# A change to a kernel

A Trainium2 kernel in raw Bass. Each change is traced through the code before it is run; then its result is given, and at the end why.

## The inputs

From the reference program:

~~~python
D_MODEL = 1024
BATCH = 1
SEQ = 1024
DEPTH = 1
ATT_HEADS = 16
ATT_KV_HEADS = 4
ATT_HEAD_DIM = D_MODEL // ATT_HEADS
ATT_WIDTH = ATT_HEADS * ATT_HEAD_DIM
ATT_KV_WIDTH = ATT_KV_HEADS * ATT_HEAD_DIM
WINDOW = 128
BLOCK = WINDOW
ROPE_THETA = 10000.0
M_HEADS = 4
M_HEAD_DIM = D_MODEL // M_HEADS
M_WIDTH = M_HEADS * M_HEAD_DIM
M_CHUNK = 64
CONV_WIDTH = 4
EPS = 1e-6
POS_OFFSET_MAX = 1024
IN_SPLITS = (ATT_WIDTH, ATT_KV_WIDTH, ATT_KV_WIDTH, ATT_WIDTH,
             M_WIDTH, M_WIDTH, M_WIDTH, M_WIDTH, M_WIDTH,
             M_HEADS, M_HEADS,
             D_MODEL, D_MODEL)
IN_WIDTH = sum(IN_SPLITS)
kernel_name = 'hybrid_swa_sink_mlstm_gated_adaln'
_drawn_inputs = setup_inputs
def setup_inputs(seed: int = 0) -> dict:
    key = jax.random.key(seed)
    ks = jax.random.split(key, 20)
    D = D_MODEL
    nrm = lambda k, shape, fan_in: jax.random.normal(k, shape, jnp.float32) * (fan_in ** -0.5)
    x = jax.random.normal(ks[0], (BATCH, SEQ, D), jnp.float32)
    c = jax.random.normal(ks[1], (BATCH, D), jnp.float32)
    offset = jax.random.randint(ks[2], (BATCH, 1), 0, POS_OFFSET_MAX, dtype=jnp.int32)
    positions = (offset + jnp.arange(SEQ, dtype=jnp.int32)[None, :]).astype(jnp.int32)
    w_ada = nrm(ks[3], (DEPTH, D, 3 * D), D)
    b_ada = 0.01 * jax.random.normal(ks[4], (DEPTH, 3 * D), jnp.float32)
    norm_w = 1.0 + 0.02 * jax.random.normal(ks[5], (DEPTH, D), jnp.float32)
    w_in = nrm(ks[6], (DEPTH, D, IN_WIDTH), D)
    b_i = 0.1 * jax.random.normal(ks[7], (DEPTH, M_HEADS), jnp.float32)
    b_f = jnp.linspace(3.0, 6.0, M_HEADS, dtype=jnp.float32)[None, :] + 0.1 * jax.random.normal(ks[8], (DEPTH, M_HEADS), jnp.float32)
    b_if = jnp.concatenate([b_i, b_f], axis=-1)
    att_sinks = 0.5 * jax.random.normal(ks[9], (DEPTH, ATT_HEADS), jnp.float32)
    conv_q = nrm(ks[10], (DEPTH, CONV_WIDTH, M_WIDTH), CONV_WIDTH)
    conv_k = nrm(ks[11], (DEPTH, CONV_WIDTH, M_WIDTH), CONV_WIDTH)
    m_norm_w = 1.0 + 0.02 * jax.random.normal(ks[12], (DEPTH, M_WIDTH), jnp.float32)
    w_att_branch = nrm(ks[13], (DEPTH, ATT_WIDTH, D), ATT_WIDTH)
    w_m_branch = nrm(ks[14], (DEPTH, M_WIDTH, D), M_WIDTH)
    w_out = nrm(ks[15], (DEPTH, D, D), D)
    final_norm_w = 1.0 + 0.02 * jax.random.normal(ks[16], (D,), jnp.float32)
    return {'x': x, 'c': c, 'positions': positions, 'w_ada': w_ada, 'b_ada': b_ada, 'norm_w': norm_w,
            'w_in': w_in, 'b_if': b_if, 'att_sinks': att_sinks, 'conv_q': conv_q, 'conv_k': conv_k,
            'm_norm_w': m_norm_w, 'w_att_branch': w_att_branch, 'w_m_branch': w_m_branch,
            'w_out': w_out, 'final_norm_w': final_norm_w}
def setup_inputs(seed=0):
    import zlib
    import numpy as np
    out = dict(_drawn_inputs(seed))
    spreads = {}
    factors = {'b_ada': 8.0,
     'norm_w': 7.333,
     'att_sinks': 200.0,
     'conv_q': 2.944,
     'conv_k': 2.836,
     'm_norm_w': 130.304,
     'final_norm_w': 24.875}
    for name, (base, spread) in spreads.items():
        noise = np.random.default_rng([zlib.crc32(name.encode()), seed]).standard_normal(out[name].shape)
        drawn = base * np.exp(spread * noise) if base else spread * noise
        out[name] = __import__('jax').numpy.asarray(drawn.astype(out[name].dtype))
    for name, factor in factors.items():
        out[name] = (out[name] * factor).astype(out[name].dtype)
    return out
~~~

## The kernel

This version passes the check below. Parts that the changes do not touch are left out, as marked.

~~~python
from contextlib import ExitStack
import numpy as np
import concourse.bass as bass
from concourse import mybir
F32 = mybir.dt.float32
F32R = mybir.dt.float32r
BF16 = mybir.dt.bfloat16
I32 = mybir.dt.int32
ALU = mybir.AluOpType
ACT = mybir.ActivationFunctionType
AX = mybir.AxisListType
P = 128
D = 1024
S = 1024
KT = D // P
NB = S // P
HALF = 512
HD = 64
# ... lines 19 to 27 left out
(AQ, AK, AV, AZ, MQ, MK, MVC, MO, MZ, MI, MF, GA, GM) = np.cumsum(
    [0, 1024, 256, 256, 1024, 1024, 1024, 1024, 1024, 1024, 4, 4, 1024]).tolist()
V_C, V_NW, V_SH, V_SC, V_CQ, V_CK, V_MN, V_N = 0, 8, 16, 24, 32, 64, 96, 104
TWO_PI = 6.283185307179586
PI_A = 6.25
PI_B = 0.033203125
PI_C = TWO_PI - PI_A - PI_B
PI_C1 = float(np.float32(round(PI_C * 2 ** 24) / 2 ** 24))
PI_C2 = PI_C - PI_C1
# ... lines 37 to 43 stand in the diff
def before(table, phase, slot=None):
    total = 0
    for name, n in table.items():
        if name == phase:
            return total
        total += n if slot is None else n[slot]
# ... lines 50 to 53 left out
    C_UNITS.append(("mv", _u))
C_UNITS += [("mo", 0), ("mo", 1), ("mo", 2), ("mo", 3)]
C_LOADS = [(MQ, 0, 0), (MQ + P, 1, 0), (MK, 2, 0), (MK + P, 3, 0), (MZ, 4, 0),
# ... lines 57 to 63 stand in the diff
def build(nc, x, c, positions, w_ada, b_ada, norm_w, w_in, b_if, att_sinks, conv_q, conv_k,
          m_norm_w, w_att, w_m, w_out, final_norm_w, inv_freq, out, row_pack, merged_dram):
    with ExitStack() as ctx:
# ... lines 67 to 69 left out
        def sem(name):
            return ctx.enter_context(nc.semaphore(name))
        def counter(name, start=1):
            s = sem(name)
            counters.append((s, start))
            return s
        def after(eng, s, n):
            eng.wait_ge(s, n + 1)
        ident = sb("ident", [P, P])
        ones = sb("ones", [P, P])
        causal = sb("causal", [P, P])
        vec_rows = sb("vec_rows", [V_N, P])
        vecs = sb("vecs", [P, V_N])
        silu_c = sb("silu_c", [P, KT])
        pos_i = sb("pos_i", [NB, P], I32)
        pos_f = sb("pos_f", [NB, P])
        pos_col = sb("pos_col", [P, NB])
        freq = sb("freq", [P, HD // 2])
# ... lines 88 to 124 left out
        def place(name, shape, dt, offset):
            at[name] = offset
            return nc.alloc_sbuf_tensor_at(name, shape, dt, offset=base + offset)
        K32 = KT * S * 4
        HT, RAW = 0, 2 * K32
        WHI, WLO = RAW + 5 * 4096, RAW + 10 * 4096
        YO = WLO + 5 * 4096
        SCR = YO + K32
        X = SCR + K32
        h_hi = place("h_hi", [P, KT, S], F32R, HT)
        h_lo = place("h_lo", [P, KT, S], F32R, HT + K32)
        raw = place("raw", [P, 5, KT, P], F32, RAW)
        w_hi = place("w_hi", [P, 5, KT, P], F32R, WHI)
        w_lo = place("w_lo", [P, 5, KT, P], F32R, WLO)
# ... lines 139 to 142 left out
        x_in = place("x_in", [P, NB, D], F32, YO)
        xnt = place("xnt", [P, KT, S], F32, SCR)
        cos = place("cos", [P, NB, HD // 2], F32, X)
        sin = place("sin", [P, NB, HD // 2], F32, X + 1024)
        later = place("later", [P, P], BF16, X + 2048)
        turned_old = place("turned_old", [P, P], BF16, X + 2304)
# ... lines 149 to 154 stand in the diff
        row_if, row_e, row_logf, row_b, row_m, row_c = (
            place(name, [P, S], F32, YO + 8192 + 4096 * n)
            for n, name in enumerate(("row_if", "row_e", "row_logf", "row_b", "row_m", "row_c")))
        row_all = place("row_all", [P, S], F32, X + 3072)
        row_keep = row_e
        roped = place("roped", [P, 2, 6, 2, 32], F32, X + 7168)
        ident_r = place("ident_r", [P, P], F32R, X + 10240)
        rot_c = place("rot_c", [P, 10, 32], F32, X + 11264)
        rot_s = place("rot_s", [P, 10, 32], F32, X + 12544)
        q_parts = place("q_parts", [P, 2, 4, 2, HD], F32R, SCR)
# ... lines 165 to 202 left out
        pp = ctx.enter_context(nc.psum_tensor("pp", [P, 8, HALF], F32))
        def bank(b):
            return pp[:, b, :]
        vec_loaded, pos_loaded, small_loaded, gate_row_loaded, dec_loaded = (
            sem("vec_loaded"), sem("pos_loaded"), sem("small_loaded"), sem("gate_row_loaded"), sem("dec_loaded"))
        x_loaded = [sem(f"x_loaded{n}") for n in range(4)]
        mod_loaded = [sem(f"mod_loaded{n}") for n in range(2 * PAIRS)]
        slot_loaded = [sem(f"slot_loaded{s}") for s in range(5)]
        w_gate_loaded = [sem(f"w_gate_loaded{n}") for n in range(2)]
        mix_loaded = [sem(f"mix_loaded{n}") for n in range(2)]
        res_loaded = x_loaded + [sem(f"res_loaded{n}") for n in range(4, NB)]
        fin_loaded = sem("fin_loaded")
        row_stored, out_stored = sem("row_stored"), sem("out_stored")
        mix_stored = [counter(f"mix_stored{n}", 16) for n in range(2)]
        slot_hi = [counter(f"slot_hi{s}") for s in range(5)]
        slot_split = [counter(f"slot_split{s}") for s in range(5)]
        slot_free = [counter(f"slot_free{s}") for s in range(5)]
        bank_full = [counter(f"bank_full{b}") for b in range(2)]
        bank_free = [counter(f"bank_free{b}") for b in range(2)]
        consts_zeroed, consts_ready, gate_slot_zeroed = sem("consts_zeroed"), sem("consts_ready"), sem("gate_slot_zeroed")
        pos_converted, vecs_turned, pos_turned, vecs_ready = sem("pos_converted"), sem("vecs_turned"), sem("pos_turned"), sem("vecs_ready")
        angle_step, sin_ready, half_sin, rope_ready = sem("angle_step"), sem("sin_ready"), sem("half_sin"), sem("rope_ready")
# ... lines 225 to 231 stand in the diff
        x_mod_ready, h_hi_ready, h_lo_ready = sem("x_mod_ready"), sem("h_hi_ready"), sem("h_lo_ready")
        gates_full, gates_out, ident_r_ready = sem("gates_full"), sem("gates_out"), sem("ident_r_ready")
        row_step, row_act, rows_turned, cols_step = sem("row_step"), sem("row_act"), sem("rows_turned"), sem("cols_step")
# ... lines 235 to 243 left out
        y_hi_ready, y_hi_late, y_lo_ready, mix_ready = sem("y_hi_ready"), sem("y_hi_late"), sem("y_lo_ready"), counter("mix_ready")
# ... lines 245 to 256 left out
        y2_hi_ready, y2_lo_ready = sem("y2_hi_ready"), sem("y2_lo_ready")
        merged_ready, g_hi_ready, g_lo_ready = (
            counter("merged_ready"), counter("g_hi_ready"), counter("g_lo_ready"))
        gate_bias_added, gate_spread, gate_ready = sem("gate_bias_added"), sem("gate_spread"), sem("gate_ready")
        res_added, res_squared, o_step, o_rms_done, out_ready = (
            sem("res_added"), sem("res_squared"), sem("o_step"), sem("o_rms_done"), sem("out_ready"))
        def unit(phase, per, i, e):
            return e % 2, before(BANK_USES, phase) + per * i + e // 2
        def use(phase, s, n):
            return before(SLOT_USES, phase, s) + n
# ... lines 267 to 275 left out
        w_in_v = w_in.rearrange("(k p) c -> p k c", p=P)
# ... lines 277 to 280 left out
        x_v = x.rearrange("(n p) d -> p n d", p=P)
        out_v = out.rearrange("(n p) d -> p n d", p=P)
        merged_v = merged_dram.rearrange("(k p) t -> p k t", p=P)
# ... lines 284 to 312 stand in the diff
            def load(src, s, uses):
                after(sp, slot_split[s], uses)
                sp.dma_start(raw[:, s, :, :], src).then_inc(slot_loaded[s], 16)
            for s in range(3, 5):
                load(w_in_v[:, :, AZ + (s - 3) * P:AZ + (s - 2) * P], s, use("A", s, 0))
            with sp.Fori(1, KVH, 1) as i:
                for s in range(2):
                    src = w_in_v[:, :, bass.ds(sp.snap(AQ + s * P + i * 256), P)]
                    load(src, s, use("A", s, 0) + i)
                src_k = w_in_v[:, :, bass.ds(sp.snap(AK + i * HD), HD)]
                src_v = w_in_v[:, :, bass.ds(sp.snap(AV + i * HD), HD)]
                after(sp, slot_split[2], use("A", 2, 0) + i)
                sp.dma_start(raw[:, 2, :, 0:HD], src_k).then_inc(slot_loaded[2], 16)
                sp.dma_start(raw[:, 2, :, HD:P], src_v).then_inc(slot_loaded[2], 16)
# ... lines 327 to 329 left out
            with sp.Fori(0, 4, 1) as i:
                for k in range(2):
# ... lines 332 to 334 left out
                    sp.dma_start(raw[:, 2 * k, :, :], src).then_inc(slot_loaded[2 * k], 16)
                    sp.dma_start(raw[:, 2 * k + 1, :, :], src_w).then_inc(slot_loaded[2 * k + 1], 16)
# ... lines 337 to 358 left out
            sp.dma_start(fin_w[:, :], final_norm_w[None, :].broadcast_to([P, D])).then_inc(fin_loaded, 16)
# ... lines 360 to 371 left out
        def _(pool):
            pool.memset(ident[:, :], 0.0).then_inc(consts_zeroed, 1)
            pool.memset(ones[:, :], 1.0).then_inc(consts_zeroed, 1)
            pool.wait_ge(consts_zeroed, 2)
            pool.affine_select(out=ident[:, :], in_=ident[:, :], compare_op=ALU.not_equal, fill=1.0, base=0,
# ... lines 377 to 383 stand in the diff
            for n in range(NB):
                pool.wait_ge(x_ms_ready, n + 1)
                pool.tensor_tensor(x_rstd[:, n:n + 1], x_ssq[:, n:n + 1], neg_half[:, n:n + 1], ALU.pow).then_inc(x_rstd_ready, 1)
# ... lines 387 to 395 left out
            def split(s, uses, loads, hi=None, lo=None):
                if hi is None:
                    after(pool, slot_free[s], uses)
                hi = w_hi[:, s, :, :] if hi is None else hi
                lo = w_lo[:, s, :, :] if lo is None else lo
                pool.wait_ge(slot_loaded[s], 16 * loads)
                parts = [slice(q * KT // 4, (q + 1) * KT // 4) for q in range(4)]
                for q in parts:
                    ins = pool.tensor_tensor(hi[:, q, :], raw[:, s, q, :], one[:, q, :], ALU.mult)
                ins.then_inc(slot_hi[s], 1)
                after(pool, slot_hi[s], uses + 1)
                for q in parts:
                    ins = pool.tensor_tensor(lo[:, q, :], raw[:, s, q, :], hi[:, q, :].bitcast(F32), ALU.subtract)
# ... lines 409 to 422 stand in the diff
            with pool.Fori(1, KVH, 1) as i:
                for s in range(5):
                    per = 2 if s == 2 else 1
                    split(s, use("A", s, 0) + i, loads("A", s, per) + per * i)
            for s in range(4):
                split(s, use("B", s, 0), loads("B", s, 1))
            after(pool, att_gated, 2 * KVH)
            for k in range(KT):
                pool.tensor_tensor(y_hi[:, k, HALF:S], y[:, k, HALF:S], ones[:, 0:1].broadcast_to([P, HALF]), ALU.mult).then_inc(y_hi_late, 1)
# ... lines 432 to 434 left out
            with pool.Fori(0, MH, 1) as i:
                for n, (_, s, k) in enumerate(C_LOADS):
                    split(s, use("C", s, k) + 2 * i, loads("C", s, k + 1) + 2 * i)
                    if n == C_MASK_AFTER - 1:
                        pool.wait_ge(dec_loaded, 16 * (i + 1))
                        d = dec[:, 0:S].rearrange("p (n t) -> p n t", n=NB)
                        pool.tensor_tensor(d, d, causal[:, None, :].broadcast_to([P, NB, P]), ALU.add).then_inc(mask_added, 1)
# ... lines 442 to 452 left out
        def _(pe):
            def passes(o, lhs, rhs, k, first, last):
                (lh, ll), (rh, rl) = lhs, rhs
                pe.matmul(o, lh, rh, start=first, stop=False)
                pe.matmul(o, lh, rl, start=False, stop=False)
                return pe.matmul(o, ll, rh, start=False, stop=last)
            def feature_unit(phase, per, i, e, s, half, src_hi, src_lo, ready=None):
# ... lines 460 to 467 left out
                ins.then_inc(bank_full[b], 1)
            def token_unit(phase, per, i, e, blk, wh, wl, n_slots):
                b, n = unit(phase, per, i, e)
                after(pe, bank_free[b], n)
                t = slice(blk * P, (blk + 1) * P)
                o = bank(b)[:, 0:n_slots * P].rearrange("p (s c) -> p s c", s=n_slots)
                for k in range(KT):
                    ins = passes(o, (h_hi[:, k, t], h_lo[:, k, t]), (wh[:, :, k, :], wl[:, :, k, :]), k, k == 0, k == KT - 1)
                ins.then_inc(bank_full[b], 1)
# ... lines 477 to 504 stand in the diff
            def turn_mod(f):
                pe.wait_ge(shift_row_out, f + 1)
                pe.wait_ge(scale_row_out, f + 1)
# ... lines 508 to 511 left out
                    pe.wait_ge(mod_row_zeroed, 1)
                for j in range(2):
                    ins = pe.transpose(bank(2)[:, j * P:(j + 1) * P], mod_row[:, j * P:(j + 1) * P], ident[:, :])
                ins.then_inc(mod_turned, 1)
# ... lines 516 to 522 stand in the diff
                        ins = pe.matmul(pp[0:GATE_COLS, 6 + half, :], w[:, 4, k, 0:GATE_COLS],
                                        h[:, k, half * HALF:(half + 1) * HALF], start=first and k == 0, stop=last and k == KT - 1,
# ... lines 525 to 538 stand in the diff
            for q in range(8, 12):
                turn_x(q)
            turn_mod(0)
            for q in range(12, 16):
                turn_x(q)
# ... lines 544 to 558 stand in the diff
                pe.transpose(bank(6)[:, 0:P], roped[:, m % 2, 4:6, :, :], ident[:, :])
            def turn_q(i, m):
                after(pe, q_lo_ready, NB * i + m + 1)
# ... lines 562 to 584 left out
            def weigh_v(i, m):
# ... lines 586 to 588 left out
                for odd in range(2):
                    for old in range(1 if m == 0 else 0, 2):
                        ins = pe.matmul(pp[odd * HD:(odd + 1) * HD, 7, 0:2 * P], v_tok[:, m - 1 + old, :],
                                        prob_t[:, old, odd * 2 * P:(odd + 1) * 2 * P],
                                        start=(old == (1 if m == 0 else 0)), stop=(old == 1), skip_group_check=True)
# ... lines 594 to 601 stand in the diff
                                after(pe, slot_split[s], use("A", s, 1) + i)
                        token_unit("A", 6, i, u, u, w_hi[:, 0:3], w_lo[:, 0:3], 3)
                    else:
                        s = 3 + (u - NB) // 2
                        if u % 2 == 0:
                            after(pe, slot_split[s], use("A", s, 1) + i)
                        feature_unit("A", 6, i, u, s, u % 2, h_hi, h_lo)
                    if u == 0 and before_head is not None:
                        weigh_v(before_head, NB - 1)
# ... lines 611 to 710 left out
            for half in range(2):
# ... lines 712 to 717 left out
                for n in range(NB):
# ... lines 719 to 723 left out
                    t = slice(n * P, (n + 1) * P)
                    for k in range(KT):
                        ins = passes(o, (g_hi[:, k, t], g_lo[:, k, t]), (wh[:, :, k, :], wl[:, :, k, :]), k, k == 0, k == KT - 1)
                    ins.then_inc(bank_full[b], 1)
        @block.scalar
        def _(act):
            def full(phase, per, i, e):
# ... lines 731 to 736 stand in the diff
            for n in range(NB):
                act.wait_ge(x_loaded[n // 2], 16)
                if n:
                    act.wait_ge(x_squared, n)
                act.activation(junk, x_in[:, n, :], ACT.Square, scale=D ** -0.5, accum_out=x_ssq[:, n:n + 1]).then_inc(x_squared, 1)
            def shift_row(f):
                act.wait_ge(mod_rows_full, f + 1)
                act.wait_ge(mod_row_zeroed, 1)
# ... lines 745 to 751 stand in the diff
                act.activation(xnt[:, q % 8, q // 8 * HALF:(q // 8 + 1) * HALF], bank(4 + q % 4), ACT.Copy).then_inc(x_evac, 1)
            for f in range(PAIRS):
                if f:
                    shift_row(f)
# ... lines 756 to 765 stand in the diff
                if n == 0:
                    act.wait_ge(gates_full, 1)
                    act.wait_ge(small_loaded, 16 * 3)
                    for half in range(2):
                        t = slice(half * HALF, (half + 1) * HALF)
# ... lines 771 to 786 left out
            def q_high(i, m):
# ... lines 788 to 790 left out
                act.activation(q_parts[:, m % 2, :, 0, :], roped[:, m % 2, 0:4, :, :].rearrange("p h a d -> p h (a d)"), ACT.Copy).then_inc(q_hi_ready, 1)
            def copy_qk(i, m):
                after(act, qk_turned, NB * i + m + 1)
                after(act, scores_full, NB * i + m)
                act.activation(q_t[:, :, :], bank(2).rearrange("p (g t) -> p g t", g=4), ACT.Copy).then_inc(qk_copied, 1)
                act.activation(k_hi[:, m * P:(m + 1) * P], bank(6)[:, 0:P], ACT.Copy).then_inc(qk_copied, 1)
# ... lines 797 to 803 left out
            def copy_att(i, m):
                after(act, att_full, NB * i + m + 1)
                dst = y[:, bass.ds(2 * i, 2), m * P:(m + 1) * P]
                act.activation(dst, bank(7)[:, 0:2 * P].rearrange("p (a t) -> p a t", a=2), ACT.Copy).then_inc(att_copied, 1)
            def attend(i, first):
                for u in range(14):
# ... lines 810 to 819 left out
                    if 9 <= u <= 12:
# ... lines 821 to 826 left out
                        act.activation(silu_az[:, (e - NB) // 2, half * HALF:(half + 1) * HALF], bank(b), ACT.Silu).then_inc(bank_free[b], 1)
# ... lines 828 to 833 left out
            for k in range(KT):
                act.activation(y_hi[:, k, 0:HALF], y[:, k, 0:HALF], ACT.Copy).then_inc(y_hi_ready, 1)
# ... lines 836 to 853 left out
            with act.Fori(0, MH, 1) as i:
                after(act, head_set, i + 1)
                for e, (kind, n) in enumerate(C_UNITS):
# ... lines 857 to 862 left out
                    if kind in ("mq", "mk"):
# ... lines 864 to 867 left out
                        act.activation(xpad[:, CW - 1 + (n % 2) * HALF:CW - 1 + (n % 2 + 1) * HALF], bank(b), ACT.Copy).then_inc(bank_free[b], 1)
                        if n % 2 and (kind, n) != ("mk", 3):
                            conv_out(i, kind, n)
                    if kind == "mv":
# ... lines 872 to 874 left out
                        act.activation(v_aug[:, n % 2, 0:MD], bank(b)[:, 0:MD], ACT.Copy).then_inc(v_ready, 1)
                        after(act, v_ready, NB * i + n + 1)
                        after(act, k_turned, NB * i + n + 1)
                        act.activation(k_w[:, n % 2, :], bank(2)[:, 0:MD], ACT.Copy, scale=h_cols[:, n, 2:3]).then_inc(k_weighted, 1)
# ... lines 879 to 892 left out
                    if (kind == "mv" and n >= 1) or (kind, n) == ("mo", 0):
                        if m:
# ... lines 895 to 897 left out
                            act.activation(inter[:, :], bank(4)[:, 0:MV], ACT.Copy, scale=h_cols[:, m, 1:2]).then_inc(inter_ready, 1)
# ... lines 899 to 905 left out
            act.dma_start(gate_row[0:1, :], b_ada[None, 2 * D:3 * D]).then_inc(gate_row_loaded, 16)
# ... lines 907 to 919 left out
            for half in range(2):
                t = slice(half * HALF, (half + 1) * HALF)
                for k in range(KT):
                    act.activation(y2_hi[:, k, t], y[:, k, t], ACT.Copy).then_inc(y2_hi_ready, 1)
# ... lines 924 to 927 left out
            with act.Fori(0, 2, 1) as i:
                load_mix(i, 0)
                for s in range(4):
                    for half in range(2):
# ... lines 932 to 936 left out
                        act.activation(dst, merged[:, None, :], ACT.Copy).then_inc(g_hi_ready, 1)
# ... lines 938 to 949 left out
        def _(dve):
            def full(phase, per, i, e):
                b, n = unit(phase, per, i, e)
                after(dve, bank_full[b], n + 1)
# ... lines 954 to 961 stand in the diff
            def norm_x(n):
                dve.wait_ge(x_rstd_ready, n + 1)
                dve.tensor_scalar(x_in[:, n, :], x_in[:, n, :], x_rstd[:, n:n + 1], None, ALU.mult).then_inc(x_normed, 1)
            shape = [P, NB, HD // 2]
# ... lines 966 to 972 stand in the diff
                elif k == 1:
                    dve.wait_ge(angle_step, 1)
                    dve.tensor_scalar(turns[:, :, :], ang[:, :, :], 1.0 / TWO_PI, None, ALU.mult).then_inc(angle_step, 1)
                elif k == 2:
                    dve.wait_ge(angle_step, 2)
                    dve.tensor_copy(turns_i[:, :, :], turns[:, :, :]).then_inc(angle_step, 1)
                elif k == 3:
                    dve.wait_ge(angle_step, 3)
                    dve.tensor_copy(turns[:, :, :], turns_i[:, :, :]).then_inc(angle_step, 1)
                elif k < 8:
                    dve.wait_ge(angle_step, k)
                    dve.scalar_tensor_tensor(out=ang[:, :, :], in0=turns[:, :, :], scalar=-(PI_A, PI_B, PI_C1, PI_C2)[k - 4],
                                             in1=ang[:, :, :], op0=ALU.mult, op1=ALU.add).then_inc(angle_step, 1)
                elif k == 8:
                    dve.wait_ge(angle_step, 8)
                    dve.tensor_scalar(ang[:, :, :], ang[:, :, :], PI_TOP, -PI_TOP, ALU.min, ALU.max).then_inc(angle_step, 1)
            mean_square(0)
            for n in range(NB):
# ... lines 991 to 998 stand in the diff
                dve.wait_ge(mod_row_zeroed, 1)
# ... lines 1000 to 1005 stand in the diff
                dve.tensor_tensor(shift[:, t], turned[:, :, 0], vecs[:, V_SH + 2 * f:V_SH + 2 * f + 2], ALU.add).then_inc(mod_step, 1)
                dve.wait_ge(mod_step, 3 * f + 2)
                dve.scalar_tensor_tensor(out=scale1[:, t], in0=scale_t[:, t], scalar=1.0, in1=vecs[:, V_NW + 2 * f:V_NW + 2 * f + 2],
# ... lines 1009 to 1025 stand in the diff
            dve.wait_ge(sin_ready, 1)
            dve.wait_ge(rope_ready, 2)
            dve.wait_ge(consts_ready, 5)
            def gate_row_step(n):
# ... lines 1030 to 1042 left out
                if n == 9:
                    dve.wait_ge(row_act, 2)
                    dve.scalar_tensor_tensor(out=row_logf[0:4, :], in0=row_if[32:36, :], scalar=0.0, in1=row_e[32:36, :],
                                             op0=ALU.min, op1=ALU.subtract).then_inc(row_step, 1)
                    dve.wait_ge(row_step, 6)
                    dve.tensor_tensor_scan(out=row_b[0:4, :], data0=row_keep[0:4, :], data1=row_logf[0:4, :], initial=0.0,
                                           op0=ALU.mult, op1=ALU.add).then_inc(row_step, 1)
                if n == 10:
                    dve.tensor_tensor_scan(out=row_m[0:4, :], data0=row_logf[0:4, :], data1=row_if[0:4, :], initial=0.0,
                                           op0=ALU.add, op1=ALU.max).then_inc(row_step, 1)
                if n == 11:
                    dve.wait_ge(row_step, 7)
                    dve.tensor_tensor(row_all[0:4, :], row_if[0:4, :], row_b[0:4, :], ALU.subtract).then_inc(row_step, 1)
                    dve.wait_ge(row_step, 8)
                    dve.tensor_tensor(row_c[0:4, :], row_b[0:4, :], row_m[0:4, :], ALU.subtract).then_inc(row_step, 1)
                    dve.tensor_copy(m_prev[:, 1:NB], row_m[0:4, P - 1:S - P:P]).then_inc(row_step, 1)
                if n == 12:
# ... lines 1060 to 1062 left out
                    dve.tensor_tensor(row_all[32:36, :].rearrange("h (n t) -> h n t", n=NB), c3,
                                      m_prev[:, :, None].broadcast_to([4, NB, P]), ALU.add).then_inc(row_step, 1)
                    dve.tensor_tensor(row_all[64:68, :].rearrange("h (n t) -> h n t", n=NB), a3,
                                      c3[:, :, P - 1:P].broadcast_to([4, NB, P]), ALU.add).then_inc(row_step, 1)
            def softmax_max(i, m):
# ... lines 1068 to 1071 left out
                dve.copy_predicated(window(1), later[:, None, :].bitcast(mybir.dt.int16).broadcast_to([P, 4, P]), old).then_inc(window_merged, 1)
                after(dve, window_merged, NB * i + m + 1)
                dve.tensor_reduce(s_max[:, :], window(1), AX.X, ALU.max).then_inc(max_done, 1)
# ... lines 1075 to 1080 left out
                dve.tensor_tensor(sink_d[:, :], neg_m[:, :], h_neg_sink[:, :, :].rearrange("p b a -> p (b a)"),
                                  ALU.subtract).then_inc(neg_m_done, 1)
            def rope(i, m):
# ... lines 1084 to 1089 left out
                dve.tensor_copy(v_tok[:, m, :], bank(b)[:, 5 * HD:6 * HD]).then_inc(v_copied, 1)
                dve.tensor_tensor(rot_c[:, :, :], qk, cos[:, m:m + 1, :].broadcast_to(tab), ALU.mult).then_inc(rope_product, 1)
                dve.tensor_tensor(rot_s[:, :, :], qk, sin[:, m:m + 1, :].broadcast_to(tab), ALU.mult).then_inc(rope_product, 1)
# ... lines 1093 to 1098 left out
                dve.tensor_tensor(r[:, 0:5, 0, :], pc[:, :, 0, :], ps[:, :, 1, :], ALU.subtract).then_inc(bank_free[b], 1)
                dve.tensor_tensor(r[:, 0:5, 1, :], pc[:, :, 1, :], ps[:, :, 0, :], ALU.add).then_inc(rope_done, 1)
# ... lines 1101 to 1103 left out
            def q_low(i, m):
                after(dve, q_hi_ready, NB * i + m + 1)
                dve.tensor_tensor(q_parts[:, m % 2, :, 1, :], roped[:, m % 2, 0:4, :, :].rearrange("p h a d -> p h (a d)"),
                                  q_parts[:, m % 2, :, 0, :].bitcast(F32), ALU.subtract).then_inc(q_lo_ready, 1)
            def k_low(i, m):
                after(dve, qk_copied, 2 * (NB * i + m + 1))
                dve.tensor_tensor(k_lo[:, m * P:(m + 1) * P], bank(6)[:, 0:P], k_hi[:, m * P:(m + 1) * P].bitcast(F32),
                                  ALU.subtract).then_inc(k_lo_ready, 1)
            def normalise(i, m):
                after(dve, exp_done, 5 * (NB * i + m + 1))
                dve.tensor_tensor(p_den[:, :], p_sum[:, :], sink_e[:, :], ALU.add).then_inc(den_step, 1)
# ... lines 1115 to 1119 left out
            def split_window(i, m):
                after(dve, probs_turned, NB * i + m + 1)
                after(dve, att_full, NB * i + m)
                for part, keep in ((0, turned_old), (1, turned_new)):
                    if m or part:
                        dve.tensor_tensor(prob_t[:, part, :].rearrange("p (g t) -> p g t", g=4),
                                          bank(5).rearrange("p (g t) -> p g t", g=4),
                                          keep[:, None, :].broadcast_to([P, 4, P]), ALU.mult).then_inc(prob_t_ready, 1)
# ... lines 1128 to 1162 left out
            for half in range(2):
                t = slice(half * HALF, (half + 1) * HALF)
                for k in range(KT):
                    dve.wait_ge(y_hi_late if half else y_hi_ready, k + 1)
                    dve.tensor_tensor(y_lo[:, k, t], y[:, k, t], y_hi[:, k, t].bitcast(F32), ALU.subtract).then_inc(y_lo_ready, 1)
# ... lines 1168 to 1201 left out
            def numerator(i, n):
# ... lines 1203 to 1205 left out
                else:
                    after(dve, inter_ready, 7 * i + n)
                    dve.tensor_tensor(num[:, n, :], inter[:, :], bank(5)[:, 0:MV], ALU.add).then_inc(num_ready, 1)
                if n < NB - 1:
                    after(dve, kv_full, 7 * i + n + 1)
                    for f in range(2):
                        if n == 0:
                            dve.tensor_copy(state[:, f, :], bank(6 + f)[:, 0:MV]).then_inc(state_ready, 1)
                        else:
                            after(dve, state_ready, 14 * i + 2 * n + f)
                            dve.scalar_tensor_tensor(out=state[:, f, :], in0=state[:, f, :], scalar=dec[:, S + n:S + n + 1],
                                                     in1=bank(6 + f)[:, 0:MV], op0=ALU.mult, op1=ALU.add).then_inc(state_ready, 1)
# ... lines 1218 to 1224 left out
            with dve.Fori(0, MH, 1) as i:
# ... lines 1226 to 1236 left out
                for e, (kind, n) in enumerate(C_UNITS):
                    b, uses = unit("C", 12, i, e)
                    if kind in ("mq", "mk") and n % 2:
# ... lines 1240 to 1244 left out
                        for j in range(CW):
                            if j == 0:
                                dve.tensor_scalar(conv[:, :], xpad[:, 0:S], taps[:, 0, n // 2:n // 2 + 1], None, ALU.mult).then_inc(conv_step, 1)
                            else:
                                after(dve, conv_step, 4 * (4 * i + f) + j)
                                dve.scalar_tensor_tensor(out=conv[:, :], in0=xpad[:, j:j + S], scalar=taps[:, j, n // 2:n // 2 + 1],
                                                         in1=conv[:, :], op0=ALU.mult, op1=ALU.add).then_inc(conv_step, 1)
# ... lines 1252 to 1255 left out
                    if (kind, n) == ("mo", 0):
                        numerator(i, NB - 1)
                        after(dve, h_squared, NB * (i + 1))
                        dve.tensor_scalar(h_ms[:, :], h_ssq[:, :], 1.0 / MD, EPS, ALU.mult, ALU.add).then_inc(h_norm_step, 1)
# ... lines 1260 to 1271 left out
                for q in range(4):
# ... lines 1273 to 1276 left out
                    dve.tensor_tensor(dst, bank(2 + q)[:, None, :], gate_m[:, f:f + 1, half * HALF:(half + 1) * HALF], ALU.mult).then_inc(ym_ready, 1)
# ... lines 1278 to 1280 left out
            with dve.Fori(0, 2, 1) as i:
                for s in range(4):
                    dve.wait_ge(w_gate_loaded[s % 2], 16 * (2 * i + s // 2 + 1))
                    after(dve, gate_sum, 4 * i + s)
                    dve.scalar_tensor_tensor(out=gate_acc[:, :], in0=w_gate[:, s % 2, :], scalar=silu_c[:, bass.ds(4 * i + s, 1)],
                                             in1=gate_acc[:, :], op0=ALU.mult, op1=ALU.add).then_inc(gate_sum, 1)
# ... lines 1287 to 1372 left out
~~~

## The check

Each version is built for the chip and then run in the instruction-level simulator with its race detector on. The run must end, and the outputs must be finite and agree with the reference within bounds. A version can fail by a data race, a semaphore race, a deadlock, NaN or inf, wrong values, a read of memory that it has not written, or a refusal by the build. The simulator fills memory that was never written with NaN and refuses most reads of bytes that still belong to an earlier tile.

## Change 1, to the kernel above

~~~diff
--- before.py
+++ after.py
@@ -37,7 +37,7 @@
 PI_TOP = 3.1415925
 SLOT_USES = {"G": (0, 0, 0, 0, 1), "A": (4,) * 5, "B": (4, 4, 4, 4, 0), "C": (8,) * 5,
              "D1": (2, 2, 2, 0, 2), "D2": (2, 2, 2, 0, 2), "E": (1, 1, 1, 1, 0), "E2": (1, 1, 1, 1, 0)}
-SLOT_DMAS = {"G": (0, 0, 0, 0, 2), "A": (4, 4, 8, 4, 4), "B": (4, 4, 4, 4, 0), "C": (8,) * 5,
+SLOT_DMAS = {"G": (0, 0, 0, 0, 1), "A": (4, 4, 8, 4, 4), "B": (4, 4, 4, 4, 0), "C": (8,) * 5,
              "D1": (2, 2, 2, 0, 2), "D2": (2, 2, 2, 0, 2), "E": (1, 1, 1, 1, 0), "E2": (1, 1, 1, 1, 0)}
 D_SLOTS = (0, 1, 2, 4)
 BANK_USES = {"A": 24, "B": 16, "C": 48, "D1": 8, "D2": 8, "E": 8}
@@ -57,7 +57,6 @@
            (MVC, 0, 1), (MVC + P, 1, 1), (MZ + P, 2, 1), (MO, 3, 1), (MO + P, 4, 1)]
 PAIRS = KT // 2
 GATE_COLS = 64
-EARLY_UNITS = 2
 C_SLOT = {"mq0": (0, 0), "mq1": (1, 0), "mk0": (2, 0), "mk1": (3, 0), "mz0": (4, 0), "mz1": (2, 1),
           "mo0": (3, 1), "mo1": (4, 1)}
 C_MASK_AFTER = 2
@@ -149,6 +148,7 @@
         turned_new = place("turned_new", [P, P], BF16, X + 2560)
         neg_col = place("neg_col", [P, 1], F32, X + 2816)
         mod_row = place("mod_row", [P, 2 * P], F32, X + 3072)
+        gate_raw = place("gate_raw", [P, KT, 8], F32, X + 4096)
         ang = place("ang", [P, NB, HD // 2], F32, X + 11264)
         turns = place("turns", [P, NB, HD // 2], F32, X + 12288)
         turns_i = place("turns_i", [P, NB, HD // 2], I32, X + 13312)
@@ -225,7 +225,7 @@
         pos_copied, sink_negated = sem("pos_copied"), sem("sink_negated")
         x_squared, x_ms_ready, x_rstd_ready, x_normed = (
             sem("x_squared"), sem("x_ms_ready"), sem("x_rstd_ready"), sem("x_normed"))
-        x_turned, x_evac = sem("x_turned"), sem("x_evac")
+        x_turned, x_evac, x_evac_dve = sem("x_turned"), sem("x_evac"), sem("x_evac_dve")
         silu_c_ready, mod_row_zeroed, mod_rows_full, mod_turned, mod_step = (
             sem("silu_c_ready"), sem("mod_row_zeroed"), sem("mod_rows_full"), sem("mod_turned"), sem("mod_step"))
         shift_row_out, scale_row_out = sem("shift_row_out"), sem("scale_row_out")
@@ -284,29 +284,22 @@
         block = ctx.enter_context(nc.Block())
         @block.sync
         def _(sp):
-            for rows, v, n in ((V_C, c, 8), (V_NW, norm_w, 8), (V_SH, b_ada[0:D], 8), (V_SC, b_ada[D:2 * D], 8),
-                               (V_CQ, conv_q, 32), (V_CK, conv_k, 32), (V_MN, m_norm_w, 8)):
-                sp.dma_start(vec_rows[rows:rows + n, :], v.rearrange("(r p) -> r p", p=P)).then_inc(vec_loaded, 16)
-            sp.dma_start(pos_i[:, :], positions.rearrange("(n p) -> n p", p=P)).then_inc(pos_loaded, 16)
             for n in range(4):
                 sp.dma_start(x_in[:, 2 * n:2 * n + 2, :], x_v[:, 2 * n:2 * n + 2, :]).then_inc(x_loaded[n], 16)
-            sp.dma_start(freq[:, :], inv_freq[None, :].broadcast_to([P, HD // 2])).then_inc(pos_loaded, 16)
             def load_mod(f):
                 for a in range(2):
                     src = w_ada_v[:, :, a * D + f * 2 * P:a * D + (f + 1) * 2 * P]
                     sp.dma_start(w_mod[f][:, a, :, :], src).then_inc(mod_loaded[2 * f + a], 16)
             load_mod(0)
-            sp.wait_ge(gate_slot_zeroed, 1)
-            sp.dma_start(raw[:, 4, :, 0:4], w_in_v[:, :, MI:MI + 4]).then_inc(slot_loaded[4], 16)
-            sp.dma_start(raw[:, 4, :, 32:36], w_in_v[:, :, MF:MF + 4]).then_inc(slot_loaded[4], 16)
+            sp.dma_start(gate_raw[:, :, :], w_in_v[:, :, MI:MI + 8]).then_inc(slot_loaded[4], 16)
+            load_mod(1)
             sp.dma_start(raw[:, 0, :, :], w_in_v[:, :, AQ:AQ + P]).then_inc(slot_loaded[0], 16)
-            load_mod(1)
+            load_mod(2)
+            sp.wait_ge(x_turned, 16)
+            load_mod(3)
             sp.dma_start(raw[:, 1, :, :], w_in_v[:, :, AQ + P:AQ + 2 * P]).then_inc(slot_loaded[1], 16)
-            load_mod(2)
             sp.dma_start(raw[:, 2, :, 0:HD], w_in_v[:, :, AK:AK + HD]).then_inc(slot_loaded[2], 16)
             sp.dma_start(raw[:, 2, :, HD:P], w_in_v[:, :, AV:AV + HD]).then_inc(slot_loaded[2], 16)
-            sp.wait_ge(x_turned, 16)
-            load_mod(3)
             for q in range(2):
                 sp.dma_start(bias_if[32 * q:32 * q + 4, :], b_if[4 * q:4 * q + 4, None]).then_inc(small_loaded, 16)
             sp.dma_start(sink[:, :], att_sinks[None, :].broadcast_to([P, 16])).then_inc(small_loaded, 16)
@@ -377,7 +370,8 @@
                                pattern=[[-1, P]], channel_multiplier=1).then_inc(consts_ready, 1)
             pool.memset(neg_half[:, :], -0.5).then_inc(consts_zeroed, 1)
             pool.memset(mod_row[:, :], 0.0).then_inc(mod_row_zeroed, 1)
-            pool.memset(raw[:, 4, :, 0:GATE_COLS], 0.0).then_inc(gate_slot_zeroed, 1)
+            for w in (w_hi, w_lo):
+                pool.memset(w[:, 4, :, 0:GATE_COLS].bitcast(F32), 0.0).then_inc(gate_slot_zeroed, 1)
             for s, start in counters:
                 pool.nop().then_inc(s, start)
             pool.wait_ge(consts_zeroed, 3)
@@ -409,14 +403,20 @@
                 ins.then_inc(slot_split[s], 1)
             def loads(phase, s, n):
                 return before(SLOT_DMAS, phase, s) + n
-            gate_one = ones[:, 0:1, None].broadcast_to([P, KT, GATE_COLS])
-            gate_raw, gate_hi, gate_lo = (t[:, 4, :, 0:GATE_COLS] for t in (raw, w_hi, w_lo))
-            pool.wait_ge(slot_loaded[4], 16 * loads("G", 4, 2))
-            pool.tensor_tensor(gate_hi, gate_raw, gate_one, ALU.mult).then_inc(slot_hi[4], 1)
+            pool.wait_ge(gate_slot_zeroed, 2)
+            pool.wait_ge(slot_loaded[4], 16 * loads("G", 4, 1))
+            gate_one = ones[:, 0:1, None].broadcast_to([P, KT, 4])
+            gate_cols = ((0, 0), (4, 32))
+            for c0, c1 in gate_cols:
+                ins = pool.tensor_tensor(w_hi[:, 4, :, c1:c1 + 4], gate_raw[:, :, c0:c0 + 4], gate_one, ALU.mult)
+            ins.then_inc(slot_hi[4], 1)
             after(pool, slot_hi[4], use("G", 4, 1))
-            pool.tensor_tensor(gate_lo, gate_raw, gate_hi.bitcast(F32), ALU.subtract).then_inc(slot_split[4], 1)
-            for s in range(3):
-                split(s, use("A", s, 0), loads("A", s, 2 if s == 2 else 1))
+            for c0, c1 in gate_cols:
+                ins = pool.tensor_tensor(w_lo[:, 4, :, c1:c1 + 4], gate_raw[:, :, c0:c0 + 4], w_hi[:, 4, :, c1:c1 + 4].bitcast(F32),
+                                         ALU.subtract)
+            ins.then_inc(slot_split[4], 1)
+            for s in range(2):
+                split(s, use("A", s, 0), loads("A", s, 1))
             pool.wait_ge(h_lo_ready, KT)
             for s in range(3, 5):
                 split(s, use("A", s, 0), loads("A", s, 1))
@@ -477,28 +477,26 @@
             pe.wait_ge(consts_ready, 1)
             pe.wait_ge(vec_loaded, 16 * 7)
             pe.transpose(bank(2)[:, 0:V_N], vec_rows[:, :], ident[0:V_N, 0:V_N]).then_inc(vecs_turned, 1)
-            pe.wait_ge(pos_converted, 1)
-            pe.transpose(bank(3)[:, 0:NB], pos_f[:, :], ident[0:NB, 0:NB]).then_inc(pos_turned, 1)
             def turn_x(q):
                 half, k = q // 8, q % 8
                 b = 4 + q % 4
                 if k == 0:
                     pe.wait_ge(x_normed, 4 * half + 4)
                 if q >= 4:
-                    pe.wait_ge(x_evac, q - 3)
+                    pe.wait_ge((x_evac, x_evac_dve)[q % 2], (q - 4) // 2 + 1)
                 for n in range(4):
                     ins = pe.transpose(bank(b)[:, n * P:(n + 1) * P], x_in[:, 4 * half + n, k * P:(k + 1) * P], ident[:, :])
                 ins.then_inc(x_turned, 1)
             def mod_rows(f):
                 if f == 0:
                     pe.wait_ge(silu_c_ready, 1)
-                    pe.wait_ge(pos_copied, 1)
                 else:
                     pe.wait_ge(shift_row_out, f)
                     pe.wait_ge(scale_row_out, f)
                 for a in range(2):
                     pe.wait_ge(mod_loaded[2 * f + a], 16)
-                    for k in range(KT):
+                for k in range(KT):
+                    for a in range(2):
                         ins = pe.matmul(pp[64 * a:64 * a + 1, 3, 0:2 * P], silu_c[:, k:k + 1], w_mod[f][:, a, k, :],
                                         start=(k == 0), stop=(k == KT - 1), skip_group_check=True)
                 ins.then_inc(mod_rows_full, 1)
@@ -516,7 +514,8 @@
             def gates(k):
                 if k == 0:
                     after(pe, slot_split[4], use("G", 4, 1))
-                    pe.wait_ge(x_evac, 16)
+                    pe.wait_ge(x_evac, 8)
+                    pe.wait_ge(x_evac_dve, 8)
                 pe.wait_ge(h_lo_ready, k + 1)
                 for w, h, first, last in ((w_hi, h_hi, True, False), (w_hi, h_lo, False, False), (w_lo, h_hi, False, True)):
                     for half in range(2):
@@ -525,14 +524,6 @@
                                         skip_group_check=True)
                 if k == KT - 1:
                     ins.then_inc(gates_full, 1)
-            def early_units(ks):
-                for k in ks:
-                    for u in range(EARLY_UNITS):
-                        t = slice(u * P, (u + 1) * P)
-                        o = bank(u)[:, 0:3 * P].rearrange("p (s c) -> p s c", s=3)
-                        ins = passes(o, (h_hi[:, k, t], h_lo[:, k, t]), (w_hi[:, 0:3, k, :], w_lo[:, 0:3, k, :]), k, k == 0, k == KT - 1)
-                        if k == KT - 1:
-                            ins.then_inc(bank_full[u], 1)
             for q in range(8):
                 turn_x(q)
             mod_rows(0)
@@ -544,15 +535,14 @@
             for f in range(1, PAIRS):
                 mod_rows(f)
                 turn_mod(f)
+                if f == 1:
+                    pe.wait_ge(pos_converted, 1)
+                    pe.wait_ge(x_squared, NB)
+                    pe.transpose(bank(1)[:, 0:NB], pos_f[:, :], ident[0:NB, 0:NB]).then_inc(pos_turned, 1)
                 for k in range(2 * f - 2, 2 * f):
                     gates(k)
-            pe.wait_ge(x_squared, NB)
-            for s in range(3):
-                after(pe, slot_split[s], use("A", s, 1))
-            early_units(range(0, KT - 2))
             for k in range(KT - 2, KT):
                 gates(k)
-            early_units(range(KT - 2, KT))
             def turn_k(i, m):
                 after(pe, rope_done, 2 * (NB * i + m + 1))
                 after(pe, k_lo_ready, NB * i + m)
@@ -594,8 +584,6 @@
                 ins.then_inc(att_full, 1)
             def attend(i, before_head=None):
                 for u in range(12):
-                    if before_head is None and u < EARLY_UNITS:
-                        continue
                     if u < NB:
                         if u == 0:
                             for s in range(3):
@@ -731,6 +719,11 @@
                 b, n = unit(phase, per, i, e)
                 after(act, bank_full[b], n + 1)
                 return b
+            for rows, v, n in ((V_C, c, 8), (V_NW, norm_w, 8), (V_SH, b_ada[0:D], 8), (V_SC, b_ada[D:2 * D], 8),
+                               (V_CQ, conv_q, 32), (V_CK, conv_k, 32), (V_MN, m_norm_w, 8)):
+                act.dma_start(vec_rows[rows:rows + n, :], v.rearrange("(r p) -> r p", p=P)).then_inc(vec_loaded, 16)
+            act.dma_start(pos_i[:, :], positions.rearrange("(n p) -> n p", p=P)).then_inc(pos_loaded, 16)
+            act.dma_start(freq[:, :], inv_freq[None, :].broadcast_to([P, HD // 2])).then_inc(pos_loaded, 16)
             act.wait_ge(vecs_ready, 1)
             act.activation(silu_c[:, :], vecs[:, V_C:V_C + KT], ACT.Silu).then_inc(silu_c_ready, 1)
             junk = pp[:, 0:2, :].rearrange("p b c -> p (b c)")
@@ -745,7 +738,7 @@
                 if f:
                     act.wait_ge(mod_turned, f)
                 act.activation(mod_row[0:1, :], pp[0:1, 3, 0:2 * P], ACT.Copy).then_inc(shift_row_out, 1)
-            for q in range(16):
+            for q in range(0, 16, 2):
                 if q == 8:
                     shift_row(0)
                 act.wait_ge(x_turned, q + 1)
@@ -756,10 +749,12 @@
                 for k in range(2 * f, 2 * f + 2):
                     act.wait_ge(x_mod_ready, k + 1)
                     act.activation(h_hi[:, k, :], xnt[:, k, :], ACT.Copy).then_inc(h_hi_ready, 1)
-                if f == 1:
+                if f == 2:
                     act.wait_ge(angle_step, 9)
                     act.activation(sin[:, :, :], ang[:, :, :], ACT.Sin).then_inc(sin_ready, 1)
                     act.activation(turns[:, :, :], ang[:, :, :], ACT.Sin, scale=0.5).then_inc(half_sin, 1)
+            act.wait_ge(slot_loaded[2], 16 * (before(SLOT_DMAS, "A", 2) + 2))
+            act.activation(w_hi[:, 2, :, :], raw[:, 2, :, :], ACT.Copy).then_inc(slot_hi[2], 1)
             act.wait_ge(h_lo_ready, KT)
             act.activation(ident_r[:, :], ident[:, :], ACT.Copy).then_inc(ident_r_ready, 1)
             def gate_row_step(n):
@@ -954,8 +949,6 @@
                 return b
             dve.wait_ge(vecs_turned, 1)
             dve.tensor_copy(vecs[:, :], bank(2)[:, 0:V_N]).then_inc(vecs_ready, 1)
-            dve.wait_ge(pos_loaded, 16 * 2)
-            dve.tensor_copy(pos_f[:, :], pos_i[:, :]).then_inc(pos_converted, 1)
             def mean_square(n):
                 dve.wait_ge(x_squared, n + 1)
                 dve.tensor_scalar(x_ssq[:, n:n + 1], x_ssq[:, n:n + 1], EPS, None, ALU.add).then_inc(x_ms_ready, 1)
@@ -966,7 +959,7 @@
             def angle_step_of(k):
                 if k == 0:
                     dve.wait_ge(pos_turned, 1)
-                    dve.tensor_copy(pos_col[:, :], bank(3)[:, 0:NB]).then_inc(pos_copied, 1)
+                    dve.tensor_copy(pos_col[:, :], bank(1)[:, 0:NB]).then_inc(pos_copied, 1)
                     dve.wait_ge(pos_copied, 1)
                     dve.tensor_tensor(ang[:, :, :], pos_col[:, :, None].broadcast_to(shape), freq[:, None, :].broadcast_to(shape),
                                       ALU.mult).then_inc(angle_step, 1)
@@ -991,8 +984,11 @@
                 if n + 1 < NB:
                     mean_square(n + 1)
                 norm_x(n)
-                angle_step_of(n)
-            angle_step_of(NB)
+            def evac_x(q):
+                dve.wait_ge(x_turned, q + 1)
+                dve.tensor_copy(xnt[:, q % 8, q // 8 * HALF:(q // 8 + 1) * HALF], bank(4 + q % 4)).then_inc(x_evac_dve, 1)
+            for q in range(1, 8, 2):
+                evac_x(q)
             for f in range(PAIRS):
                 t = slice(2 * f, 2 * f + 2)
                 dve.wait_ge(mod_rows_full, f + 1)
@@ -1000,6 +996,9 @@
                 if f:
                     dve.wait_ge(mod_turned, f)
                 dve.tensor_copy(mod_row[64:65, :], pp[64:65, 3, 0:2 * P]).then_inc(scale_row_out, 1)
+                if f == 0:
+                    for q in range(9, 16, 2):
+                        evac_x(q)
                 dve.wait_ge(mod_turned, f + 1)
                 turned = bank(2)[:, 0:2 * P].rearrange("p (j c) -> p j c", j=2)
                 dve.tensor_tensor(scale_t[:, t], turned[:, :, 64], vecs[:, V_SC + 2 * f:V_SC + 2 * f + 2], ALU.add).then_inc(mod_step, 1)
@@ -1009,17 +1008,27 @@
                                          op0=ALU.add, op1=ALU.mult).then_inc(mod_step, 1)
                 dve.wait_ge(mod_step, 3 * f + 3)
                 for k in range(2 * f, 2 * f + 2):
-                    dve.wait_ge(x_evac, NB + k + 1)
+                    if k % 2 == 0:
+                        dve.wait_ge(x_evac, (NB + k) // 2 + 1)
+                    else:
+                        dve.wait_ge(x_evac_dve, (NB + k) // 2 + 1)
                     dve.tensor_scalar(xnt[:, k, :], xnt[:, k, :], scale1[:, k:k + 1], shift[:, k:k + 1],
                                       ALU.mult, ALU.add).then_inc(x_mod_ready, 1)
                 for k in range(2 * f, 2 * f + 2):
                     dve.wait_ge(h_hi_ready, k + 1)
                     dve.tensor_tensor(h_lo[:, k, :], xnt[:, k, :], h_hi[:, k, :].bitcast(F32), ALU.subtract).then_inc(h_lo_ready, 1)
-                if f == 2:
-                    dve.wait_ge(half_sin, 1)
-                    dve.tensor_tensor(turns[:, :, :], turns[:, :, :], turns[:, :, :], ALU.mult).then_inc(rope_ready, 1)
-                    dve.wait_ge(rope_ready, 1)
-                    dve.tensor_scalar(cos[:, :, :], turns[:, :, :], -2.0, 1.0, ALU.mult, ALU.add).then_inc(rope_ready, 1)
+                if f == 0:
+                    dve.wait_ge(pos_loaded, 16 * 2)
+                    dve.tensor_copy(pos_f[:, :], pos_i[:, :]).then_inc(pos_converted, 1)
+                if f == 1:
+                    for n in range(NB + 1):
+                        angle_step_of(n)
+            after(dve, slot_hi[2], use("A", 2, 1))
+            dve.tensor_tensor(w_lo[:, 2, :, :], raw[:, 2, :, :], w_hi[:, 2, :, :].bitcast(F32), ALU.subtract).then_inc(slot_split[2], 1)
+            dve.wait_ge(half_sin, 1)
+            dve.tensor_tensor(turns[:, :, :], turns[:, :, :], turns[:, :, :], ALU.mult).then_inc(rope_ready, 1)
+            dve.wait_ge(rope_ready, 1)
+            dve.tensor_scalar(cos[:, :, :], turns[:, :, :], -2.0, 1.0, ALU.mult, ALU.add).then_inc(rope_ready, 1)
             dve.wait_ge(small_loaded, 16 * 3)
             dve.tensor_scalar(neg_sink[:, :], sink[:, :], -1.0, None, ALU.mult).then_inc(sink_negated, 1)
             dve.wait_ge(sink_negated, 1)
~~~

### Trace

1. Hunks in order.
- `SLOT_DMAS["G"]` slot 4 goes from 2 to 1, and `EARLY_UNITS` goes.
- `gate_raw` [P,8,8] F32 is placed at X+4096, and semaphore `x_evac_dve` is new.
- SP loses the vec/pos/freq loads. The gate weights become one DMA into `gate_raw`. The raw[1] and raw[2] loads now follow `x_turned` 16.
- Pool zeroes `w_hi[:,4]` and `w_lo[:,4]` columns 0:64, splits gate columns in two pieces, and splits only slots 0 and 1 early.
- PE: pos transpose moves from bank 3 to bank 1 inside f==1, x evacuation waits split by parity, `mod_rows` swaps its loops, early units go.
- ACT: issues nine DMAs, evacuates even q, runs Sin at f==2, writes `w_hi[:,2]`.
- DVE: evacuates odd q, delays angles to f==1, writes `w_lo[:,2]`, computes cos after the loop.

2. Space for `gate_raw`. It is 8*8*4 = 256 bytes, X+4096 to X+4352. `mod_row` is X+3072 plus 1024 bytes, ending at X+4096. `row_all` covers X+3072 to X+7168 and does overlap. Can DVE write `row_all` before Pool has read `gate_raw`? The printed writers are in `gate_row_step`, after DVE's f loop. DVE's f=2 trip needs `mod_rows_full` 3. PE issues `mod_rows(2)` after `gates(0)`, which waits `after(pe, slot_split[4], use("G", 4, 1))`, set after Pool's last gate read. That closes it.

3. Gate data. `w_in_v[:, :, MI:MI + 8]` covers MI (4 columns) then MF (4), so `gate_cols` (0,0),(4,32) reproduces the old columns. Count: `loads("G",4,1)` = 1, so Pool waits 16, which one DMA gives. For A, `before` gives 1, first load 2, wait 32. The A load of raw[4] waits `slot_split[4]` >= 2, after the gate split, so no two DMAs share the semaphore in flight.

4. Are columns 4:32 and 36:64 of slot 4 written before PE reads 0:GATE_COLS? Both memsets increment `gate_slot_zeroed`, and Pool waits 2 before the products, which orders its cores too. The high products put one increment on the second piece; each Pool core runs its own share in order, and the partitions match. `after(pool, slot_hi[4], 1)` waits 2 (start 1 plus 1), then the low pieces use [P,8,4] operands throughout. The memset goes through `.bitcast(F32)` into F32R bytes; the value 0.0 is the same in either. Whether a builder check objects to that producer, the Trainium skill does not say; it remains a small risk.

5. Evacuation. Even q go to ACT, odd to DVE. Bank is 4+q%4, so q reuses the bank of q-4, of the same parity. q=4 waits `x_evac` 1 (q=0); q=5 waits `x_evac_dve` 1 (q=1); q=10 waits 4 (q=6, fourth even); q=15 waits 6 (q=11, sixth odd). DVE's modulation: k=0 waits `x_evac` 5 (q=8, fifth even), k=1 waits `x_evac_dve` 5 (q=9), k=7 waits 8 (q=15). `gates(0)` waits 8 and 8 before writing banks 6 and 7. All printed waits fit the new maximum of 8.

6. Does the handoff deadlock around q=8? PE runs q 0..7, `mod_rows(0)`, q 8..11, `turn_mod(0)`, q 12..15. DVE normalises all eight blocks, evacuates 1,3,5,7, then waits `mod_rows_full` 1, writes the scale row, then evacuates 9..15. ACT evacuates 0,2,4,6, then `shift_row(0)` at q==8, which the step-2 range does reach. `turn_mod(0)` has both rows; q=12 needs ACT's q=8 and q=13 needs DVE's q=9, both already possible. SP's wait on `x_turned` 16 needs only `load_mod(0)`, x, and ACT's vec loads, all issued earlier. No cycle.

7. `mod_rows` now alternates a=0 and a=1 with `start=(k == 0)` in bank 3. Does the second start wipe the first group's bits? Outputs are partition 0 and partition 64, quadrants 0 and 2. The Trainium skill's PSUM page says the clear covers the bank only in the quadrants written, and that groups in different quadrants are independent. The second start is at a different column tile. The increment sits on the last matmul, a=1, k=7, and matmuls complete in order. Both `mod_loaded` waits come first. Sums hold.

8. Position path. Bank 1 holds ACT's `junk`; PE waits `x_squared` NB first. `pos_f` is written at the end of DVE's f==0, after `pos_loaded` 32. PE transposes after `turn_mod(1)`, which depends on f=1 rows. DVE's f==1 tail waits `pos_turned`, then runs `angle_step_of(0..8)`: nine increments, each k waiting k. ACT at f==2 waits 9 for Sin; DVE's f==2 work before it does not wait on Sin. `half_sin` is awaited after the loop, `rope_ready` reaches 2. Bank 3 no longer holds positions, so dropping PE's `pos_copied` wait leaves nothing exposed.

9. Can token unit u=1 overwrite bank 1 while DVE reads it? PE reaches `attend` after `gates(7)`, which waits `h_lo_ready` 8. DVE posts that in f=3, after waiting `pos_copied` in f==1. Ordered. Bank 0 is covered by the `x_squared` wait.

10. Slot 2. ACT waits `slot_loaded[2]` >= 32, both halves, writes `w_hi[:,2]`, increments `slot_hi[2]`. DVE waits 2 (start 1 plus ACT's), writes `w_lo[:,2]`, increments `slot_split[2]`. Could a later Pool increment of the same semaphores meet that wait? Pool at i=1 first waits `slot_free[2]` >= 2, after PE used slot 2, which waited `slot_split[2]`. Pool's start nop precedes `x_rstd_ready`, hence precedes ACT's increment. SP's reload of raw[2] waits `slot_split[2]` >= 2, after both reads. Pool's next load count is 2+2 = 4, matching two more DMAs. Clean.

11. Removed early units. `attend(0)` now runs u=0,1: `bank_free` >= 1 holds from the start value, and the three `slot_split` waits at u==0 replace the removed ones. `bank_full` still reaches 1 on each bank, so consumers' counts stay. The rest of the `attend` body (611 on) is left out, so what u=0,1 adds there cannot be seen. `w_mod` placement is likewise left out; loads 1 and 2 had no wait before either, and load 3 keeps its `x_turned` wait.

12. ACT's DMAs: vec rows total 7*16 against PE's 112, pos and freq total 32. Plain copies from ACT are HWDGE, which is legal.

13. Weighing: no printed line gives a fault. The riskiest new access is the slot 2 handover between ACT, DVE and later Pool, closed by `after(dve, slot_hi[2], use("A", 2, 1))` and the `slot_free[2]` wait. The remaining doubt is the F32 memset of F32R bytes and the unseen `attend` body. The forecast is a pass.

Verdict before the run: it passes the check (chance of passing: 83 in 100).

### Result

The version passed the check. It also gave the right result on a Trainium2 chip.

## Why change 1 passed

A near version failed with a data race:

~~~text
PsumBankConflict: PSUM bank conflict (core 0): DVE READ(pp) and the earlier PE WRITE(pp) both use PSUM bank 2, partitions 0-31, and nothing orders them: the earlier instruction is PE instruction #102 and engine DVE is only synchronized with PE instructions through #101.
Prior Instruction I-1306 :  PE Matmult wait:S[pos_converted]>=1 out=[dt.float32@pp_set+1280:[[4096, 128], [1, 8]]] in=[dt.float32@ident_set:[[128, 8], [1, 8]], dt.float32@pos_f_set:[[128, 8], [1, 128]]] start_tensor_calc=True stop_tensor_calc=True is_transpose=True tile_size=(32, 128) tile_position=(0, 0)  update:S[pos_turned]++1
[cut]
~~~

From that version to this one:

~~~diff
--- before.py
+++ after.py
@@ -538,5 +538,6 @@
                 if f == 1:
                     pe.wait_ge(pos_converted, 1)
-                    pe.transpose(bank(2)[:, 2 * P:2 * P + NB], pos_f[:, :], ident[0:NB, 0:NB]).then_inc(pos_turned, 1)
+                    pe.wait_ge(x_squared, NB)
+                    pe.transpose(bank(1)[:, 0:NB], pos_f[:, :], ident[0:NB, 0:NB]).then_inc(pos_turned, 1)
                 for k in range(2 * f - 2, 2 * f):
                     gates(k)
@@ -959,5 +960,5 @@
                 if k == 0:
                     dve.wait_ge(pos_turned, 1)
-                    dve.tensor_copy(pos_col[:, :], bank(2)[:, 2 * P:2 * P + NB]).then_inc(pos_copied, 1)
+                    dve.tensor_copy(pos_col[:, :], bank(1)[:, 0:NB]).then_inc(pos_copied, 1)
                     dve.wait_ge(pos_copied, 1)
                     dve.tensor_tensor(ang[:, :, :], pos_col[:, :, None].broadcast_to(shape), freq[:, None, :].broadcast_to(shape),
~~~

The place most easily broken is the moved position transpose. PE issues it right after `turn_mod(1)`, while DVE is likely still reading that turn's result from bank 2 for `scale_t` and `shift`.

The near version put positions in the same bank, `bank(2)[:, 2 * P:2 * P + NB]`, behind `pe.wait_ge(pos_converted, 1)` alone. The message names that write: offset 1280 is 2*512 + 256 elements, so bank 2, column 256. DVE was synchronized only through PE #101, likely the last transpose of `turn_mod(1)`; the write is #102. The DVE instruction is cut, so the `turned` read is likely, not named. Columns 0 to 255 and 256 to 263 are disjoint, yet the conflict goes by bank and partitions. That rule is in the message and in the PSUM page of the Trainium skill.

The passing version uses `bank(1)[:, 0:NB]`. ACT's `junk` covers banks 0 and 1, and `pe.wait_ge(x_squared, NB)` orders the eight Square writes before the transpose. DVE copies after `pos_turned`. The next printed PE use of bank 1, `token_unit` at u=1, follows `gates(7)`, whose `h_lo_ready` 8 DVE posts after `pos_copied`.

The trace in hindsight. The forecast was right. Steps 8 and 9 decided the bank question: `x_squared` guards `junk`, and `h_lo_ready` orders the next use of bank 1. Step 13 ranked the slot 2 handover as riskiest, while the near version failed at the transpose. Two statements in step 11 are false, though neither changes the outcome. Loads 1 and 2 of `w_mod` did have a wait ahead of them before: the old SP order put `sp.wait_ge(gate_slot_zeroed, 1)` before `load_mod(1)` and `load_mod(2)`, and the change removes it. And `bank_full` starts at 1, so one unit brings it to 2, which is what the first consumers' waits ask for, not to 1. The pass settles the doubt in step 4: this build accepted the `.bitcast(F32)` memset of `w_hi` and `w_lo`. Steps 11 and 13 left the rest of `attend` and the `w_mod` placement open, as those lines are left out; the run showed no fault there.

To carry over. When a PSUM result is moved to another bank or later in an engine's order, list the other engines' accesses still open in that bank, since disjoint columns do not separate them, and find the wait that orders each.
